# Reordering of the early FFN products against the second-half norm sums in the output-projection stage, with scheduling-only edges on TensorE

A Trainium2 kernel in Tile, reviewed for correctness before it was run.

## The reference

~~~python
import math
import jax, jax.numpy as jnp
from jax import lax
import numpy as np
D_MODEL = 1024
BATCH = 1
SEQ = 1024
DEPTH = 1
CONV_WIDTH = D_MODEL // 2
CONV_KERNEL = 31
N_HEADS = 8
HEAD_DIM = 64
ATT_WIDTH = N_HEADS * HEAD_DIM
N_BRANCH = 2
D_FF = -(-8 * D_MODEL // (3 * 256)) * 256
IN_COLS = 2 * CONV_WIDTH + 3 * ATT_WIDTH + N_BRANCH * D_MODEL
Q_BLOCK = 128
EPS = 1e-6
kernel_name = "hybrid_conformer_stickbreaking_block"
def rmsnorm(x, g):
    xf = x.astype(jnp.float32)
    y = xf * lax.rsqrt(jnp.mean(xf * xf, axis=-1, keepdims=True) + EPS)
    return (y * g.astype(jnp.float32)).astype(x.dtype)
def layernorm(x, g, b):
    xf = x.astype(jnp.float32)
    mu = jnp.mean(xf, axis=-1, keepdims=True)
    xc = xf - mu
    y = xc * lax.rsqrt(jnp.mean(xc * xc, axis=-1, keepdims=True) + EPS)
    return (y * g.astype(jnp.float32) + b.astype(jnp.float32)).astype(x.dtype)
def causal_depthwise_conv(u, w, b):
    ch = u.shape[-1]
    y = lax.conv_general_dilated(
        u, w[:, None, :].astype(u.dtype), window_strides=(1,), padding=[(CONV_KERNEL - 1, 0)],
        dimension_numbers=("NWC", "WIO", "NWC"), feature_group_count=ch)
    return y + b
def stick_breaking_attention(q, k, v):
    s_len = q.shape[1]
    scale = 1.0 / math.sqrt(q.shape[-1])
    qf = q.astype(jnp.float32) * scale
    kf = k.astype(jnp.float32)
    vf = v.astype(jnp.float32)
    outs = []
    for start in range(0, s_len, Q_BLOCK):
        end = start + Q_BLOCK
        z = jnp.einsum("bqhd,bkhd->bhqk", qf[:, start:end], kf[:, :end])
        t_idx = start + jnp.arange(Q_BLOCK)[:, None]
        s_idx = jnp.arange(end)[None, :]
        causal = s_idx < t_idx
        log_keep = jnp.where(causal, jax.nn.log_sigmoid(-z), 0.0)
        log_after = lax.cumsum(log_keep, axis=3, reverse=True) - log_keep
        a = jnp.where(causal, jnp.exp(jax.nn.log_sigmoid(z) + log_after), 0.0)
        outs.append(jnp.einsum("bhqk,bkhd->bqhd", a, vf[:, :end]))
    return jnp.concatenate(outs, axis=1).astype(q.dtype)
def hybrid_mixer(h, w_in, conv_w, conv_b, conv_ln_g, conv_ln_b, w_conv_out, w_att_out, w_o):
    b, s, _ = h.shape
    proj = h @ w_in
    glu_in, qkv, gates = jnp.split(proj, [2 * CONV_WIDTH, 2 * CONV_WIDTH + 3 * ATT_WIDTH], axis=-1)
    u_val, u_gate = jnp.split(glu_in, 2, axis=-1)
    u = u_val * jax.nn.sigmoid(u_gate)
    u = causal_depthwise_conv(u, conv_w, conv_b)
    u = jax.nn.silu(layernorm(u, conv_ln_g, conv_ln_b))
    y_conv = u @ w_conv_out
    qkv = qkv.reshape(b, s, 3, N_HEADS, HEAD_DIM)
    o = stick_breaking_attention(qkv[:, :, 0], qkv[:, :, 1], qkv[:, :, 2])
    y_att = o.reshape(b, s, ATT_WIDTH) @ w_att_out
    g_conv, g_att = jnp.split(gates, 2, axis=-1)
    merged = jax.nn.sigmoid(g_conv) * y_conv + jax.nn.sigmoid(g_att) * y_att
    return merged @ w_o
def swiglu_ffn(h, w_ffn_in, w_ffn_out):
    gate, up = jnp.split(h @ w_ffn_in, 2, axis=-1)
    return (jax.nn.silu(gate) * up) @ w_ffn_out
def _normal(k, shape, scale):
    return jax.random.normal(k, shape, jnp.float32) * scale
def setup_inputs(seed: int = 0) -> dict:
    key = jax.random.key(seed)
    ks = jax.random.split(key, 20)
    D = D_MODEL
    return {
        "x": _normal(ks[0], (BATCH, SEQ, D), 1.0),
        "c": _normal(ks[1], (BATCH, D), 1.0),
        "ada_w": _normal(ks[2], (DEPTH, D, 6 * D), D ** -0.5),
        "ada_b": _normal(ks[3], (DEPTH, 6 * D), 0.02),
        "pre_mix_g": 1.0 + _normal(ks[4], (DEPTH, D), 0.02),
        "post_mix_g": 1.0 + _normal(ks[5], (DEPTH, D), 0.02),
        "pre_ffn_g": 1.0 + _normal(ks[6], (DEPTH, D), 0.02),
        "post_ffn_g": 1.0 + _normal(ks[7], (DEPTH, D), 0.02),
        "w_in": _normal(ks[8], (DEPTH, D, IN_COLS), D ** -0.5),
        "conv_w": _normal(ks[9], (DEPTH, CONV_KERNEL, CONV_WIDTH), CONV_KERNEL ** -0.5),
        "conv_b": _normal(ks[10], (DEPTH, CONV_WIDTH), 0.02),
        "conv_ln_g": 1.0 + _normal(ks[11], (DEPTH, CONV_WIDTH), 0.02),
        "conv_ln_b": _normal(ks[12], (DEPTH, CONV_WIDTH), 0.02),
        "w_conv_out": _normal(ks[13], (DEPTH, CONV_WIDTH, D), CONV_WIDTH ** -0.5),
        "w_att_out": _normal(ks[14], (DEPTH, ATT_WIDTH, D), ATT_WIDTH ** -0.5),
        "w_o": _normal(ks[15], (DEPTH, D, D), D ** -0.5),
        "w_ffn_in": _normal(ks[16], (DEPTH, D, 2 * D_FF), D ** -0.5),
        "w_ffn_out": _normal(ks[17], (DEPTH, D_FF, D), D_FF ** -0.5),
    }
def reference(x, c, ada_w, ada_b, pre_mix_g, post_mix_g, pre_ffn_g, post_ffn_g, w_in, conv_w, conv_b,
              conv_ln_g, conv_ln_b, w_conv_out, w_att_out, w_o, w_ffn_in, w_ffn_out):
    c_act = jax.nn.silu(c)
    for l in range(DEPTH):
        mod = c_act @ ada_w[l] + ada_b[l]
        sh1, sc1, ga1, sh2, sc2, ga2 = [m[:, None, :] for m in jnp.split(mod, 6, axis=-1)]
        h = rmsnorm(x, pre_mix_g[l]) * (1.0 + sc1) + sh1
        y = hybrid_mixer(h, w_in[l], conv_w[l], conv_b[l], conv_ln_g[l], conv_ln_b[l],
                         w_conv_out[l], w_att_out[l], w_o[l])
        x = x + ga1 * rmsnorm(y, post_mix_g[l])
        h = rmsnorm(x, pre_ffn_g[l]) * (1.0 + sc2) + sh2
        y = swiglu_ffn(h, w_ffn_in[l], w_ffn_out[l])
        x = x + ga2 * rmsnorm(y, post_ffn_g[l])
    return x
_drawn_inputs = setup_inputs
def setup_inputs(seed=0):
    import zlib
    import numpy as np
    out = dict(_drawn_inputs(seed))
    spreads = {}
    factors = {'pre_mix_g': 4.644,
     'post_mix_g': 4.761,
     'pre_ffn_g': 4.712,
     'post_ffn_g': 23.298,
     'conv_b': 6.61,
     'conv_ln_g': 25.892,
     'conv_ln_b': 26.178}
    for name, (base, spread) in spreads.items():
        noise = np.random.default_rng([zlib.crc32(name.encode()), seed]).standard_normal(out[name].shape)
        drawn = base * np.exp(spread * noise) if base else spread * noise
        out[name] = __import__('jax').numpy.asarray(drawn.astype(out[name].dtype))
    for name, factor in factors.items():
        out[name] = (out[name] * factor).astype(out[name].dtype)
    return out
~~~

## The kernel before

This version passed the check below.

Parts that the change does not touch are left out, as marked.

~~~python
from collections import deque
from contextlib import ExitStack
from itertools import count
import concourse.bass as bass
import concourse.tile as tile
from concourse import mybir
from concourse._compat import with_exitstack
from concourse.masks import make_identity
F32 = mybir.dt.float32
F32R = mybir.dt.float32r
BF16 = mybir.dt.bfloat16
AF = mybir.ActivationFunctionType
ALU = mybir.AluOpType
PSUM = bass.MemoryType.PSUM
DRAM = bass.MemoryType.DRAM
P = 128
D = 1024
T = 1024
KT = D // P
CH = 512
NCH = T // CH
HD = 64
TAPS = 31
CONVT = 4
PH = 8
CG = P // PH
NG = P // CG
TM = T // PH
SH = (TAPS - 2) // PH + 2
CVT = NG * SH * P // T
FT = 22
EPS = 1e-6
NEG = -1e30
W0_AT = (1, 2, 3)
SH_DVE = (6, 7)
LATER = 100000
NPL = 2
GORDER = (0, 1, 2, 3, 4, 5, 6, 7)
NXT = 7
NWT = 4
LN_PRI = 100
LN_DVE0 = ()
LN_DVE1 = ()
SILU_POOL = (3,)
LN_AT = 0
T_AT = (1, 1, 2, 2)
SOONER = 5000
A2_AT = (0, 4, 8, 8)
EARLY = 9
CORDER = [(0, 1, 2, 3)] * 6 + [(3, 2, 1, 0)] * 2
FH = FT // 2
NH = KT // 2
GT = 5
LASTJ = 2
AHEAD = 2
FIN_AT = (8, 8)
W2_AT = tuple(range(EARLY, EARLY + FH))
W2_LATER = 100
W_S3, W_S1, W_S2, W_S4 = range(4)
C_PRE1, C_POST1, C_PRE2, C_POST2 = 0, 8, 16, 24
C_ADAB = 32
C_CB = 80
C_LNG = C_CB + CONVT * NG
C_LNB = C_LNG + CONVT
C_CCOL = C_LNB + CONVT
NVEC = C_CCOL + KT
@with_exitstack
def tile_block(ctx: ExitStack, tc: tile.TileContext, xT, vecs, crow, ada1, ada2, win, wv, wcv, wat, wo, w1, w2, cvw, out):
    nc = tc.nc
    act, dve, pool, pe = nc.scalar, nc.vector, nc.gpsimd, nc.tensor
    def mkpool(stack, name, bufs=1, **kw):
        return stack.enter_context(tc.tile_pool(name=name, bufs=bufs, reuse_waits="tile", **kw))
# ... lines 73 to 75 left out
    dp = ctx.enter_context(tc.tile_pool(name="dp", bufs=1, space=DRAM))
    x1_d = [dp.tile([P, T], F32, name=f"x1_d{k}") for k in range(KT)]
    o_d = [dp.tile([P, T], F32, name=f"o_d{k}") for k in range(4)]
    v_d = [dp.tile([NG, P, TM], F32, name=f"v_d{k}") for k in range(CONVT)]
    u_d = [dp.tile([NG, P, TM], F32, name=f"u_d{k}") for k in range(CONVT)]
    s_d = [dp.tile([P, T], F32, name=f"s_d{n}") for n in range(2 * KT)]
    t_d = [dp.tile([P, 4, 2, CH], F32, name=f"t_d{j}") for j in range(KT // 2)]
    e_d0 = [dp.tile([P, CH], F32, name=f"e_d0_{i}") for i in range(KT)]
    g_d = [dp.tile([P, 2, 2, CH], F32, name=f"g_d{k}") for k in range(FH)]
    w_d = [dp.tile([P, 4, 2, CH], F32, name=f"w_d{k}") for k in range(FH)]
    wo_d = [dp.tile([P, 2, T], F32, name=f"wo_d{n}") for n in range(KT)]
    we_d = [dp.tile([P, 2, T], F32, name=f"we_d{f}") for f in range(EARLY)]
# ... lines 88 to 90 left out
    def load(dst, src):
        nc.sync.dma_start(dst, src)
    def store(dst, src):
        nc.gpsimd.dma_start(dst, src)
    vec = small.tile([P, NVEC], F32, name="vec")
    with tc.high_priority(offset=3 * SOONER):
        load(vec, vecs)
    ident = small.tile([P, P], F32, name="ident")
    make_identity(nc, ident)
    identb = small.tile([P, P], BF16, name="identb")
    make_identity(nc, identb)
    ones = small.tile([P, P], F32, name="ones")
    pool.memset(ones, 1.0)
    zeros = small.tile([P, P], F32, name="zeros")
    pool.memset(zeros, 0.0)
    mask = small.tile([P, P], BF16, name="mask")
# ... lines 107 to 109 left out
    eps = small.tile([P, 1], F32, name="eps")
    pool.memset(eps, EPS)
    mod = small.tile([P, 48], F32, name="mod")
    scale1 = small.tile([P, KT], F32, name="scale1")
    scale2 = small.tile([P, KT], F32, name="scale2")
    gpost1 = small.tile([P, KT], F32, name="gpost1")
    gpost2 = small.tile([P, KT], F32, name="gpost2")
    def dot_c(w, cb, col, on_dve=True):
        if on_dve:
            dve.scalar_tensor_tensor(w, w, 1.0, cb, op0=ALU.mult, op1=ALU.mult, accum_out=mod[:, col:col + 1])
        else:
            pool.tensor_tensor(w, w, cb, op=ALU.mult)
            act.activation(w, w, AF.Copy, accum_out=mod[:, col:col + 1])
    def add_bias(c0, c1):
        dve.tensor_tensor(mod[:, c0:c1], mod[:, c0:c1], vec[:, C_ADAB + c0:C_ADAB + c1], op=ALU.add)
# ... lines 125 to 135 left out
    def copy_to(eng, dst, src):
        if eng is act:
            act.activation(dst, src, AF.Copy)
        else:
            eng.tensor_copy(dst, src)
    def load_w(src, name, hi_eng=act, lo_eng=pool):
        raw = wp.tile([P, T], F32, tag="wraw", name=f"{name}_raw")
        load(raw, src)
        hi = wp.tile([P, T], F32R, tag="whi", name=f"{name}_hi")
        lo = wp.tile([P, T], F32R, tag="wlo", name=f"{name}_lo")
# ... lines 146 to 148 left out
    def gemm(banks, w, a, kts, woff=0):
        (whi, wlo), (ahi, alo) = w, a
        kl = list(kts)
        n = len(kl)
        for i, k in enumerate(kl):
            cols = slice(woff + i * P, woff + (i + 1) * P)
            for s, (st, mv) in enumerate(((whi, ahi), (whi, alo), (wlo, ahi))):
                for c, bank in banks.items():
                    pe.matmul(bank, st[:, cols], mv[k][:, c * CH:(c + 1) * CH], start=(i == 0 and s == 0),
                              stop=(i == n - 1 and s == 2))
    def keep_w(dst, w):
        for i in range(2):
            store(dst[:, i], w[i].bitcast(F32))
    def kept_w(src, name):
        w = tuple(wp.tile([P, T], F32R, tag=tag, name=f"{name}_{tag}") for tag in ("whi", "wlo"))
# ... lines 164 to 172 left out
    def bank(name):
        return psm.tile([P, CH], F32, tag="main", name=name)
# ... lines 175 to 178 left out
    with ExitStack() as s0:
        p0 = mkpool(s0, "p0")
        ps0 = mkpool(s0, "ps0", space=PSUM)
        def sq_tile0(name):
            return p0.tile([P, T], F32, tag="sq", name=name, bufs=2)
        cb = sgp.tile([P, D], F32, name="cb", bufs=1)
        aws, xs, w0s = {}, [], []
        with tc.high_priority(offset=2 * SOONER):
            for k in range(KT):
                xk = p0.tile([P, T], F32, name=f"x{k}")
# ... lines 189 to 191 left out
        def load_ada(k):
            aws[k] = p0.tile([P, 2, D], F32, tag="ada_w", name=f"ada_w{k}", bufs=5)
            load(aws[k], ada1[k])
        pvar = [ps0.tile([P, CH], F32, tag="pvar", name=f"pvar{c}", bufs=2) for c in range(NCH)]
        psh = ps0.tile([P, KT], F32, name="psh")
        rstd = p0.tile([P, T], F32, name="rstd0")
        csil = small.tile([P, KT], F32, name="csil")
        sc1 = small.tile([P, KT], F32, name="sc1")
# ... lines 200 to 203 left out
        with tc.high_priority(offset=SOONER):
# ... lines 205 to 209 left out
            for k in range(KT):
                if k == 0:
                    act.activation(rstd, xs[k], AF.Square)
                else:
                    sq = sq_tile0(f"sq{k}")
                    act.activation(sq, xs[k], AF.Square)
                    dve.tensor_tensor(rstd, rstd, sq, op=ALU.add)
            csig = sq_tile0("csig")
            act.activation(csig, cb, AF.Sigmoid, bias=0.0, scale=1.0)
            dve.tensor_tensor(cb, cb, csig, op=ALU.mult)
            warm = small.tile([P, 1], F32, name="warm")
            act.activation(warm, csig[:, 0:1], AF.Abs_reciprocal_sqrt, bias=eps, scale=0.0)
            for c in range(NCH):
                pe.matmul(pvar[c], ones, rstd[:, c * CH:(c + 1) * CH], start=True, stop=True)
        with tc.high_priority(offset=2 * SOONER):
            for c in range(NCH):
                m, a = (p0.tile([P, CH], F32, tag="nr", name=f"nr{c}{i}", bufs=4) for i in range(2))
                rstd_from(rstd[:, c * CH:(c + 1) * CH], m, a, pvar[c], D)
        q0b = banks2("pq0")
        k0b = {0: bank("pk0_0"), 1: psv.tile([P, CH], F32, tag="av", name="pk0_1")}
        gg0b = {c: ps0.tile([P, CH], F32, tag="pvar", name=f"pgg0_{c}", bufs=2) for c in range(NCH)}
        def gemm_k(banks, w, k):
            cols = slice(k * P, (k + 1) * P)
            for s, (st, mv) in enumerate(((0, 0), (0, 1), (1, 0))):
                for c, bank_ in banks.items():
                    pe.matmul(bank_, w[st][:, cols], h[mv][k][:, c * CH:(c + 1) * CH], start=(k == 0 and s == 0),
                              stop=(k == KT - 1 and s == 2))
        for k in range(KT):
            with tc.high_priority(offset=SOONER):
# ... lines 239 to 242 left out
                else:
                    for kt in range(KT):
                        pe.matmul(psh[:, k:k + 1], aws[k][:, 0, kt * P:(kt + 1) * P], csil[:, kt:kt + 1],
                                  start=(kt == 0), stop=(kt == KT - 1))
                    act.activation(shift, psh[:, k:k + 1], AF.Identity, bias=vec[:, C_ADAB + k:C_ADAB + k + 1],
# ... lines 248 to 253 left out
                hi, lo = (hp.tile([P, T], F32R, tag="act", name=f"{nm}{k}") for nm in ("hhi", "hlo"))
# ... lines 255 to 261 left out
        for c in range(NCH):
            sg = sgp.tile([P, CH], F32, tag="sg", name=f"sg0_{c}", bufs=2)
# ... lines 264 to 266 left out
    HK = KT // 2
    GPAIRS = GORDER[:KT - NPL]
    PLAIN = [2 * i + q for i in GORDER[KT - NPL:] for q in range(2)]
    B0 = {}
    def w_op(name, src, hi_eng, lo_eng):
        t = wp.tile([P, 2, CH], F32R, tag=("whi", "wlo")[next(uid) % 2], name=name)
# ... lines 273 to 275 left out
    def prod0(bank_, w, b):
        for j in range(HK):
            cols = slice(j * P, (j + 1) * P)
            if b[0] == "T":
                mvs = B0[b, j][:, 0], B0[b, j][:, 1]
            else:
                k = j + (HK if b in ("B21", "B22") else 0)
                cs = slice(CH, T) if b == "B22" else slice(0, CH)
                mvs = hhi[k][:, cs], hlo[k][:, cs]
            for s, (st, mv) in enumerate(((0, 0), (0, 1), (1, 0))):
                pe.matmul(bank_, w[st][:, cols], mvs[mv], start=(j == 0 and s == 0),
                          stop=(j == HK - 1 and s == 2))
    with ExitStack() as sC:
        pc = mkpool(sC, "pc")
        with ExitStack() as sA:
# ... lines 291 to 293 left out
            def glu(ct):
                u = pc.tile([P, T], F32, tag="u", name=f"u{ct}", bufs=1)
# ... lines 296 to 301 left out
                for c in range(NCH if ct else 0):
                    sg = sgp.tile([P, CH], F32, tag="sg", name=f"sg{ct}_{c}", bufs=2)
# ... lines 304 to 308 left out
                for c in range(NCH):
                    ms = slice(c * (CH // PH), (c + 1) * (CH // PH))
                    vr, sr = (t.rearrange("p (m r) -> p m r", r=PH) for t in (vb[c], sgs[c]))
                    dve.tensor_tensor(u_mr[:, ms], vr, sr, op=ALU.mult)
                load(channels(v_d[ct]), u)
            def conv(ct):
                ph = pc.tile([P, NG, SH - 1 + TM], F32, tag="ph", name=f"ph{ct}", bufs=1)
# ... lines 316 to 318 left out
                for hf in range(2):
                    cv = bank(f"pcv{ct}_{hf}")
                    o = sgp.tile([P, NG // 2, TM], F32, tag="sg", name=f"co{ct}_{hf}", bufs=2)
                    for gi in range(NG // 2):
                        g = hf * (NG // 2) + gi
                        for d in range(SH):
                            n, at = divmod((g * SH + d) * P, T)
                            if n == len(wts):
                                wts.append(wp.tile([P, T], F32, tag="wraw", name=f"cvw{ct}_{n}"))
# ... lines 328 to 335 left out
            def v_half(hf):
                w = [load_w(wv[hf, g], f"wv{hf}_{g}", act, pool if hf else dve) for g in range(2)]
                tiles = []
                for tb in range(KT):
                    if tb % 2 == 0:
                        vslot = pa.tile([P, 2, 4, 2, HD], F32R, tag="vst", name=f"vst{hf}_{tb}", bufs=4)
# ... lines 342 to 355 left out
            def qk_pair(p):
                qs = [pc.tile([P, T], F32R, tag="qst", name=f"qst{p}_{i}", bufs=3) for i in range(2)]
                ks = [pc.tile([P, T], F32R, tag="kst", name=f"kst{p}_{i}", bufs=3) for i in range(2)]
                kl = [pc.tile([P, T], F32R, tag="klo", name=f"klo{p}_{i}", bufs=3) for i in range(2)]
                A, B = slice(0, HD), slice(HD, P)
# ... lines 361 to 386 left out
            def head(p, hh, qst, kst, klo, vts, oT):
# ... lines 388 to 393 left out
                for ci, c in enumerate(order):
                    if ci % 2 == 0:
                        av = psv.tile([P, CH], F32, tag="av", name=f"av{tag}_{c}")
# ... lines 397 to 399 left out
                    for sc in range(nsc - 1, -1, -1):
                        probs = []
                        for i in (2 * c, 2 * c + 1):
                            W = P * (i + 1)
                            if i not in kaps:
                                kaps[i] = pa.tile([P, T], F32, tag="kap", name=f"ka{tag}_{i}", bufs=2)
# ... lines 406 to 408 left out
                            beta = pa.tile([P, CH], F32, tag="beta", name=f"be{tag}_{i}_{sc}", bufs=4)
                            tcols = slice(i * P, (i + 1) * P)
                            z = psz.tile([P, CH], F32, tag="z", name=f"z{tag}_{i}_{sc}")
# ... lines 412 to 427 left out
                        for jp in range(min(c, 2 * sc + 1), 2 * sc - 1, -1):
                            tr = pst.tile([P, CH], F32, tag="tr", name=f"tr{tag}_{c}_{jp}")
# ... lines 430 to 436 left out
                            ahi = pa.tile([P, CH], F32R, tag="ahi", name=f"ahi{tag}_{c}_{jp}", bufs=2)
                            alo = pa.tile([P, CH], F32R, tag="alo", name=f"alo{tag}_{c}_{jp}", bufs=2)
# ... lines 439 to 450 left out
            def attend(p, qk, vts):
                qs, ks, kl = qk
                oT = pa.tile([P, T], F32, tag="oT", name=f"oT{p}", bufs=1)
                nxt = None
                for hh in range(2):
                    with tc.high_priority(offset=SOONER):
                        head(p, hh, qs[hh], ks[hh], kl[hh], vts, oT)
                    if hh == 0 and p < 3:
                        nxt = qk_pair(p + 1)
                with tc.high_priority(offset=SOONER):
# ... lines 461 to 463 left out
            def ada2_dots(n):
                for _ in range(n):
                    col = a2.popleft()
                    w = pa.tile([P, D], F32, tag="aw", name=f"ada2_{col}", bufs=2)
                    load(w, ada2[col - 2 * KT])
                    dot_c(w, cb, col)
            def t_ops(p):
                for j in range(HK):
                    if T_AT[j] != p:
                        continue
                    f = [wp.tile([P, T], F32, tag="wraw", name=f"f{q}_{j}") for q in range(2)]
                    dve.tensor_tensor(f[0], hhi[j], hlo[j], op=ALU.add)
                    dve.tensor_tensor(f[1], hhi[HK + j], hlo[HK + j], op=ALU.add)
                    b11, b12, b21, b22 = f[0][:, :CH], f[0][:, CH:], f[1][:, :CH], f[1][:, CH:]
                    dve.tensor_tensor(b11, b12, b11, op=ALU.subtract)
# ... lines 479 to 481 left out
                    for q, src in enumerate((b11, b12, b21, b22)):
                        o = wp.tile([P, 2, CH], F32R, tag=("whi", "wlo")[q % 2], name=f"fo{q}_{j}")
# ... lines 484 to 498 left out
            for n in PLAIN:
                gb = banks2(f"pg{n}")
                gemm(gb, load_w(win[20 + n], f"wg{n}"), h, range(KT))
                for c in range(NCH):
                    sg = sgp.tile([P, CH], F32, tag="sg", name=f"sg{n}_{c}", bufs=2)
# ... lines 504 to 511 left out
            for i in GPAIRS:
                raw = wp.tile([P, T], F32, tag="wraw", name=f"ew{i}")
                load(raw, win[20 + 2 * i])
                e = [sgp.tile([P, CH], F32, tag="sg", name=f"ee{q}_{i}", bufs=2) for q in range(2)]
                k1 = bank(f"k1_{i}")
                prod0(k1, w_op(f"a11_{i}", raw[:, :CH], act, pool), "B11")
                act.activation(e[0], k1, AF.Copy)
                load(e_d0[i], e[0])
                k2 = bank(f"k2_{i}")
                prod0(k2, w_op(f"a12_{i}", raw[:, CH:], act, pool), "B21")
                dve.tensor_tensor(e[1], k2, e[0], op=ALU.add)
                act.activation(e[1], e[1], AF.Sigmoid, bias=0.0, scale=1.0)
                load(s_d[2 * i][:, :CH], e[1])
    sV.close()
    with ExitStack() as sG:
        pg = mkpool(sG, "pg")
        psg = mkpool(sG, "psg", 4, space=PSUM)
        def ot(name, dt=F32):
            return pg.tile([P, 2, CH], dt, tag="op", name=name, bufs=16)
        def xt(name):
            return pg.tile([P, CH], F32, tag="x", name=name, bufs=NXT)
        def st(name):
            return pg.tile([P, CH], F32, tag="s", name=name, bufs=NWT)
        uidg = count()
        def bkg(name):
            if next(uidg) % 7 in (1, 4, 6):
                return bank(name)
            return psg.tile([P, CH], F32, tag="m", name=name)
# ... lines 540 to 546 left out
        for b, q in (("T2", 3), ("T3", 1), ("T4", 2), ("T1", 0)):
            for j in range(HK):
                t = ot(f"{b}o_{j}", F32R)
                load(t.bitcast(F32), t_d[j][:, q])
                B0[b, j] = t
        pairs, p1s = {}, {}
        def pair_load(i):
            wg = wp.tile([P, T], F32, tag="wraw", name=f"gw{i}a")
            load(wg, win[20 + 2 * i])
            wu = wp.tile([P, T], F32, tag="wraw", name=f"gw{i}b")
# ... lines 557 to 563 left out
        def other_five(i):
            wg, wu = pairs[i]
            p1 = p1s[i]
            a11, a12, a21, a22 = wg[:, :CH], wg[:, CH:], wu[:, :CH], wu[:, CH:]
            s1, s2, s3 = (st(f"g{nm}_{i}") for nm in ("s1", "s2", "s3"))
            v, w_, c21 = xt(f"gv_{i}"), xt(f"gw_{i}"), xt(f"gc_{i}")
            dve.tensor_tensor(s1, a21, a22, op=ALU.add)
# ... lines 571 to 595 left out
        def split_r(src, names, hi_eng, lo_eng):
            hi, lo = (hp.tile([P, T], F32R, tag="act", name=nm) for nm in names)
# ... lines 598 to 600 left out
        def ln_all():
            for ct in range(CONVT):
                t = hp.tile([P, T], F32, tag="act", name=f"cr{ct}")
                load(t, channels(u_d[ct]))
                cacc.append(t)
            for c in range(NCH):
                cs = slice(c * CH, (c + 1) * CH)
                la, lm, ls = (hp.tile([P, 2, CH], F32, tag="act", name=f"l{nm}{c}") for nm in "ams")
                s0_, s1_, mean = la[:, 0], la[:, 1], lm[:, 0]
# ... lines 610 to 613 left out
                pm = psg.tile([P, CH], F32, tag="ln", name=f"lnm{c}", bufs=1)
                pe.matmul(pm, ones, s0_, start=True, stop=True)
                act.activation(mean, pm, AF.Copy, bias=0.0, scale=1.0 / 512)
                for ct in range(CONVT):
                    dve.tensor_tensor(cacc[ct][:, cs], cacc[ct][:, cs], mean, op=ALU.subtract)
# ... lines 619 to 623 left out
                pvv = psg.tile([P, CH], F32, tag="ln", name=f"lnv{c}", bufs=1)
                pe.matmul(pvv, ones, s1_, start=True, stop=True)
                rstd_from(s0_, lm[:, 1], s1_, pvv, 512)
                for ct in range(CONVT):
                    dve.tensor_tensor(cacc[ct][:, cs], cacc[ct][:, cs], s0_, op=ALU.mult)
            for ct in range(CONVT):
# ... lines 630 to 632 left out
                sg = hp.tile([P, T], F32, tag="act", name=f"csig{ct}")
                act.activation(sg, a, AF.Sigmoid, bias=0.0, scale=1.0)
                o = hp.tile([P, T], F32, tag="act", name=f"csil{ct}")
# ... lines 636 to 639 left out
        def y_conv(n):
# ... lines 641 to 646 left out
            for c in range(NCH):
                cs = slice(c * CH, (c + 1) * CH)
                dve.tensor_tensor(y[:, cs], yb[c], y[:, cs], op=ALU.mult)
            yc.append(y)
        pair_load(GPAIRS[0])
        for q, i in enumerate(GPAIRS):
            if q + 1 < len(GPAIRS):
                pair_load(GPAIRS[q + 1])
# ... lines 655 to 662 left out
        for n in range(KT):
            y_conv(n)
            keep_w(we_d[n], load_w(w1[n], f"we{n}", act, dve))
        ohi, olo = [], []
        for p in range(4):
            of = wp.tile([P, T], F32, tag="wraw", name=f"of{p}")
# ... lines 669 to 675 left out
        for n in range(KT):
# ... lines 677 to 682 left out
            for c in range(NCH):
                cs = slice(c * CH, (c + 1) * CH)
                load(sg[c], s_d[8 + n][:, cs])
                dve.tensor_tensor(sg[c], yb[c], sg[c], op=ALU.mult)
# ... lines 687 to 694 left out
    def op_tile(name):
        nops[0] += 1
        if nops[0] <= 12:
            return po_.tile([P, 2, CH], F32R, tag="op", name=name, bufs=12)
        return hp.tile([P, 2, CH], F32R, tag="act", name=name)
# ... lines 700 to 704 left out
    HK = KT // 2
    B = {}
    e_d = [dp.tile([P, 2, CH], F32, name=f"e_d{f}") for f in range(EARLY)]
# ... lines 708 to 710 left out
    def vt(name, dt=F32):
        return pv.tile([P, CH], dt, tag="v", name=name)
    def dbank(name):
        return psd.tile([P, CH], F32, tag="main", name=name)
    if True:
        def rstd_tile(name, ps_sum):
            r = vt(name)
            m, a = (vt(f"{name}{i}") for i in "ma")
            rstd_from(r, m, a, ps_sum, D)
            return r
        h2 = {}
        def w_o(c):
            ys = []
            acc = vt(f"ysum{c}")
            for n in range(KT):
                yb = dbank(f"pwo{c}_{n}")
                if c == 0:
                    w = load_w(wo[n], f"wo{n}", act, dve)
                    keep_w(wo_d[n], w)
                else:
                    w = kept_w(wo_d[n], f"wok{n}")
                gemm({c: yb}, w, (mhi, mlo), range(KT))
                if c == 0 and n == KT // 2:
                    keep_w(we_d[KT], load_w(w1[KT], f"we{KT}", act, dve))
                y = vt(f"y{c}_{n}")
                act.activation(y, yb, AF.Identity, bias=0.0, scale=gpost1[:, n:n + 1])
                if n == 0:
                    act.activation(acc, yb, AF.Square)
                else:
                    sq = vt(f"ysq{c}_{n}")
                    act.activation(sq, yb, AF.Square)
                    dve.tensor_tensor(acc, acc, sq, op=ALU.add)
                ys.append(y)
            return ys, acc
        def mid(c, ys, acc):
            cs = slice(c * CH, (c + 1) * CH)
            psq = dbank(f"psq{c}")
            pe.matmul(psq, ones, acc, start=True, stop=True)
            rs = rstd_tile(f"yrs{c}", psq)
            acc2 = vt(f"xsum{c}") if c == 0 else None
            psx = dbank(f"psx{c}")
            for n in range(KT):
                y = ys[n]
                if n % 2 == 0:
                    xr2 = po_.tile([P, 2, CH], F32, tag="op", name=f"xr{c}_{n}", bufs=12)
# ... lines 756 to 758 left out
                dve.tensor_tensor(y, y, xr, op=ALU.add)
                store(x1_d[n][:, cs], y)
                if c == 0 and n == 0:
                    act.activation(acc2, y, AF.Square)
                else:
                    if c == 0:
                        sq = vt(f"xsq{c}_{n}")
                    else:
                        if n % 2 == 0:
                            sq2 = hp.tile([P, 2, CH], F32, tag="act", name=f"xsq{c}_{n}")
                        sq = sq2[:, n % 2]
                    act.activation(sq, y, AF.Square)
                    if c == 0:
                        dve.tensor_tensor(acc2, acc2, sq, op=ALU.add)
                    else:
                        pe.matmul(psx, ones, sq, start=(n == 0), stop=(n == KT - 1))
            if c == 0:
                pe.matmul(psx, ones, acc2, start=True, stop=True)
            rs2 = rstd_tile(f"xrs{c}", psx)
            for n in (0, 4, 1, 5, 2, 6, 3, 7):
                y = ys[n]
                dve.tensor_tensor(y, y, rs2, op=ALU.mult)
                act.activation(y, y, AF.Identity, bias=mod[:, 24 + n:25 + n], scale=scale2[:, n:n + 1])
                h2[n, c] = y
                if c == 0:
                    B[("B11" if n < HK else "B21"), n % HK] = make_op(f"b{n}_0", y, dve, dve)
        mid(0, *w_o(0))
        y1 = w_o(1)
        with tc.high_priority(offset=300):
            mid(1, *y1)
        for f in range(EARLY):
            wf = kept_w(we_d[f], f"wek{f}")
            e = [vt(f"e{f}_{i}") for i in range(2)]
            for i, bn in enumerate(("B11", "B21")):
                kb = dbank(f"ke{f}_{i}")
                for j in range(HK):
                    cols = slice(i * CH + j * P, i * CH + (j + 1) * P)
                    t = B[bn, j]
                    for q, (st, mv) in enumerate(((0, 0), (0, 1), (1, 0))):
                        pe.matmul(kb, wf[st][:, cols], t[:, mv], start=(j == 0 and q == 0),
                                  stop=(j == HK - 1 and q == 2))
                if i == 0:
                    act.activation(e[0], kb, AF.Copy)
                else:
                    dve.tensor_tensor(e[1], kb, e[0], op=ALU.add)
                store(e_d[f][:, i], e[i])
        with tc.high_priority(offset=600):
            for j in range(HK):
                b11, b12, b21, b22 = h2[j, 0], h2[j, 1], h2[HK + j, 0], h2[HK + j, 1]
                t2 = vt(f"t2_{j}")
                dve.tensor_tensor(b11, b12, b11, op=ALU.subtract)
                dve.tensor_tensor(t2, b22, b11, op=ALU.subtract)
                dve.tensor_tensor(b21, b21, t2, op=ALU.subtract)
                B["T2", j] = make_op(f"t2_{j}o", t2, act, dve)
        with tc.high_priority(offset=500):
            for j in range(HK):
                B["T1", j] = make_op(f"t1_{j}o", h2[j, 0], act, dve)
        with tc.high_priority(offset=200):
            for j in range(HK):
                b12, b22 = h2[j, 1], h2[HK + j, 1]
                dve.tensor_tensor(b12, b22, b12, op=ALU.subtract)
                B["T3", j] = make_op(f"t3_{j}o", b12, act, dve)
        for j in range(HK):
            B["B22", j] = make_op(f"b22_{j}", h2[HK + j, 1], act, dve)
        for j in range(HK):
            B["T4", j] = make_op(f"t4_{j}o", h2[HK + j, 0], act, dve)
    if True:
        def w_op(name, src, hi_eng, lo_eng):
            t = wp.tile([P, 2, CH], F32R, tag=("whi", "wlo")[next(uid) % 2], name=name)
            copy_to(hi_eng, t[:, 0], src)
            lo_eng.tensor_tensor(t[:, 1], src, t[:, 0], op=ALU.subtract)
            return t[:, 0], t[:, 1]
        def prod(bank_, w, b, first=True):
            hi, lo = w
            for j in range(HK):
                cols = slice(j * P, (j + 1) * P)
                t = B[b, j]
                for s, (st, mv) in enumerate(((hi, 0), (hi, 1), (lo, 0))):
                    pe.matmul(bank_, st[:, cols], t[:, mv], start=(first and j == 0 and s == 0),
                              stop=(j == HK - 1 and s == 2), skip_group_check=not first)
        def w2_forms(j):
            a11, a12, a21, a22 = (vt(f"w2r{q}_{j}") for q in range(4))
            for q, t in enumerate((a11, a12, a21, a22)):
                load(t, w2[j][:, q])
            def put(i, src):
                hi, lo = (vt(f"w2{nm}_{j}_{i}", F32R) for nm in "hl")
                copy_to(act, hi, src)
                dve.tensor_tensor(lo, src, hi, op=ALU.subtract)
                for q, t in enumerate((hi, lo)):
                    store(w_d[j][:, i, q], t.bitcast(F32))
            dve.tensor_tensor(a22, a21, a22, op=ALU.add)
            put(W_S1, a22)
# ... lines 851 to 856 left out
        for f in range(FT):
            wg = wp.tile([P, T], F32, tag="wraw", name=f"w1g{f}")
            load(wg, w1[f])
            wu = wp.tile([P, T], F32, tag="wraw", name=f"w1u{f}")
            load(wu, w1[FT + f])
            a11, a12, a21, a22 = wg[:, :CH], wg[:, CH:], wu[:, :CH], wu[:, CH:]
            def bk(nm):
                return dbank(f"{nm}_{f}")
            early = f < EARLY
            if early:
                s2 = vt(f"s2_{f}")
                with tc.high_priority(offset=1000 if f == 0 else 0):
                    dve.tensor_tensor(a11, a11, a21, op=ALU.subtract)
# ... lines 870 to 874 left out
            ka, kc = bk("ka"), bk("kc")
            p1 = vt(f"p1_{f}")
            sil0 = vt(f"sil0_{f}")
            if early:
                load(p1, e_d[f][:, 0])
                load(sil0, e_d[f][:, 1])
            else:
                prod(ka, w_op(f"a11_{f}", a11, act, dve), "B11")
                act.activation(p1, ka, AF.Copy)
                kb = bk("kb")
                prod(kb, w_op(f"a12_{f}", a12, act, dve), "B21")
                dve.tensor_tensor(sil0, kb, p1, op=ALU.add)
            act.activation(sil0, sil0, AF.Silu, bias=0.0, scale=1.0)
            def take(dst, src):
                if early:
                    dve.tensor_tensor(dst, src, p1, op=ALU.add)
                else:
                    act.activation(dst, src, AF.Copy)
            if not early:
                s1 = vt(f"s1_{f}")
                dve.tensor_tensor(s1, a21, a22, op=ALU.add)
                s2 = vt(f"s2_{f}")
                dve.tensor_tensor(s2, s1, a11, op=ALU.subtract)
                s2o = w_op(f"s2o_{f}", s2, act, dve)
            prod(ka, s2o, "T2", early)
            u2 = vt(f"u2_{f}")
            take(u2, ka)
            if not early:
                s1o = w_op(f"s1o_{f}", s1, act, dve)
            prod(kc, s1o, "T1")
            w_ = vt(f"w_{f}")
            take(w_, kc)
            if not early:
                s3 = vt(f"s3_{f}")
                dve.tensor_tensor(s3, a11, a21, op=ALU.subtract)
            prod(ka, w_op(f"s3o_{f}", s3, act, dve), "T3", False)
# ... lines 911 to 916 left out
            dve.tensor_tensor(w_, w_, u2, op=ALU.mult)
            store(g_d[f % FH][:, f // FH, 1], w_)
            prod(ka, w_op(f"a22_{f}", a22, act, dve), "T4", False)
            if early:
                dve.tensor_tensor(p1, ka, p1, op=ALU.add)
                dve.tensor_tensor(sil0, p1, sil0, op=ALU.mult)
            else:
                dve.tensor_tensor(sil0, ka, sil0, op=ALU.mult)
            store(g_d[f % FH][:, f // FH, 0], sil0)
            if f in W2_AT:
                with tc.high_priority(offset=-W2_LATER):
                    w2_forms(W2_AT.index(f))
    sD.close()
    with ExitStack() as sG:
        pg = mkpool(sG, "pg")
        psg = mkpool(sG, "psg", 4, space=PSUM)
        def g_tile(name):
            return po_.tile([P, 2, CH], F32, tag="op", name=name, bufs=12)
        def h_tile(name, dt=F32):
            return hp.tile([P, 2, CH], dt, tag="act", name=name)
        def x_tile(name):
            return pg.tile([P, 2, CH], F32, tag="xr", name=name, bufs=4)
        def bank(name):
            return psg.tile([P, CH], F32, tag="main", name=name)
        def op2(name, src, hi_eng, lo_eng, t=None):
            if t is None:
                t = pg.tile([P, 2, CH], F32R, tag="gt", name=name, bufs=GT)
# ... lines 944 to 946 left out
        def wop2(name, src, hi_eng, lo_eng):
            t = wp.tile([P, 2, CH], F32R, tag=("whi", "wlo")[next(uid) % 2], name=name)
# ... lines 949 to 951 left out
        ka = [psg.tile([P, CH], F32, tag="ka", name=f"ka_{n}") for n in range(NH)]
        def mm(dst, w, g, n, first, last, more=False):
            cols = slice(n * P, (n + 1) * P)
            for s, (st, mv) in enumerate(((0, 0), (0, 1), (1, 0))):
                pe.matmul(dst, w[st][:, cols], g[mv], start=first and s == 0, stop=last and s == 2,
                          skip_group_check=more)
        ahead = deque()
        def pull(n):
            while todo and len(ahead) < n:
                fn, j = todo.popleft()
                ahead.append(fn(j))
        def sweep(name, prep, first, kc=None):
            bks = [ka, kc or [bank(f"{name}_{n}") for n in range(NH)]]
            kept = []
            for j in range(FH):
                pull(1 + AHEAD)
                ops = prep(j, ahead.popleft())
                if j < FH - LASTJ:
                    for i in range(2):
                        for n in range(NH):
                            mm(bks[i][n], *ops[i], n, first[i] and j == 0, False, not first[i])
                else:
                    kept.append(ops)
            pull(AHEAD)
            for i in range(2):
                for n in range(NH):
                    for jj, ops in enumerate(kept):
                        mm(bks[i][n], *ops[i], n, False, jj == LASTJ - 1, not first[i])
            return bks[1]
# ... lines 981 to 984 left out
        X = [g_tile(f"X{j}") for j in range(FH)]
        Y = [h_tile(f"Y{j}") for j in range(FH)]
        T4 = []
        def w_ready(j, i):
            t = wp.tile([P, 2, CH], F32R, tag=("whi", "wlo")[next(uid) % 2], name=f"w2f{i}_{j}")
            load(t.bitcast(F32), w_d[j][:, i])
            return t[:, 0], t[:, 1]
        def load1(j):
            x = X[j]
            w = wp.tile([P, 2, CH], F32, tag="wraw", name=f"wa_{j}")
# ... lines 995 to 1024 left out
        def load4(j):
            w = wp.tile([P, 2, CH], F32, tag="wraw", name=f"wd_{j}")
# ... lines 1027 to 1036 left out
        def sq_tile(name):
            return po_.tile([P, CH], F32, tag="wt", name=name, bufs=3)
        def sum_sq(name, ys):
            acc = pg.tile([P, CH], F32, tag="acc", name=name, bufs=2)
            for n, y in enumerate(ys):
                if n == 0:
                    act.activation(acc, y, AF.Square)
                else:
                    sq = sq_tile(f"{name}_{n}")
                    act.activation(sq, y, AF.Square)
                    add(dve, acc, acc, sq)
            return acc
        def finish(c, h, ps_sum, yy, last=None):
            n = ps_sum.shape[-1]
            cols = slice(h * n, (h + 1) * n)
            dcols = slice(c * CH + h * n, c * CH + (h + 1) * n)
            rs = pg.tile([P, CH], F32, tag="rs", name=f"frs{c}{h}", bufs=2)[:, :n]
            m, a = (sq_tile(f"frs{c}{h}{i}")[:, :n] for i in "ma")
            rstd_from(rs, m, a, ps_sum, D)
            for m in range(4):
                xr = xrs[c, m]
                y = ytile[yy[m // 2], m % 2]
                for i in range(2):
                    yi = y[:, i, cols]
                    if c == 0 and m < 2:
                        dve.tensor_tensor(yi, yi, rs, op=ALU.mult)
                    else:
                        src = last[2 * (m - 2) + i][:, cols] if last else yi
                        dve.scalar_tensor_tensor(yi, src, gpost2[:, 2 * m + i:2 * m + i + 1], rs, op0=ALU.mult,
                                                 op1=ALU.mult)
                    add(dve, yi, yi, xr[:, i, cols])
                load(out[2 * m:2 * m + 2, :, dcols].rearrange("n p t -> p n t"), y[:, :, cols])
        xrs = {}
        def load_x1(c, alloc):
# ... lines 1071 to 1075 left out
        c11_d = dp.tile([P, NH, CH], F32, name="c11_d")
        c12 = out_tiles("c12", (h_tile, h_tile))
        c22 = out_tiles("c22", (h_tile, g_tile))
        b2 = sweep("pa", prep1, (True, True))
        c11 = out_tiles("c11", (x_tile, x_tile))
        for n in range(NH):
            act.activation(c11[n], ka[n], AF.Copy)
        for n in range(NH):
            add(dve, c11[n], b2[n], c11[n])
# ... lines 1085 to 1098 left out
        W = CH // 2
# ... lines 1100 to 1146 left out
def kernel(**inputs):
# ... lines 1148 to 1190 left out
    for name, arr in host.items():
        arr = np.ascontiguousarray(arr)
        arrays[f"in_{name}_dram"] = arr
        args.append(nc.dram_tensor(f"in_{name}_dram", arr.shape, mybir.dt.from_np(arr.dtype), kind="ExternalInput").ap())
    args.append(nc.dram_tensor("out_0_dram", (KT, P, T), F32, kind="ExternalOutput").ap())
# ... lines 1196 to 1201 left out
~~~

## The change

The second half of the mid-block norm is a long chain: square sum, rstd, residual add, squares, second square sum. TensorE has little to do while it runs, although the early first-layer FFN products on `B11` and `B21` need only first-half data. The change traces those products after the operand forms, so that the forms come first. It also adds a no-sync edge from a table, `SUM_AT`, so that a norm-sum matmul is issued behind a chosen early product and TensorE is filled in the meantime.

~~~diff
--- before.py
+++ after.py
@@ -43,8 +43,9 @@
 LN_DVE1 = ()
 SILU_POOL = (3,)
 LN_AT = 0
 T_AT = (1, 1, 2, 2)
+SUM_AT = {0: ((1, 0),)}
 SOONER = 5000
 A2_AT = (0, 4, 8, 8)
 EARLY = 9
 CORDER = [(0, 1, 2, 3)] * 6 + [(3, 2, 1, 0)] * 2
@@ -718,8 +719,12 @@
             m, a = (vt(f"{name}{i}") for i in "ma")
             rstd_from(r, m, a, ps_sum, D)
             return r
         h2 = {}
+        sums = {}
+        def behind(ins, other):
+            tc.add_manual_dep(ins.ins, other.ins.name, mybir.DependencyInfo(
+                mybir.DependencyClass.NoSync, mybir.DependencyReason.SCHED_ONLY), reason="issue order")
         def w_o(c):
             ys = []
             acc = vt(f"ysum{c}")
             for n in range(KT):
@@ -744,9 +749,9 @@
             return ys, acc
         def mid(c, ys, acc):
             cs = slice(c * CH, (c + 1) * CH)
             psq = dbank(f"psq{c}")
-            pe.matmul(psq, ones, acc, start=True, stop=True)
+            sums[c, -1] = pe.matmul(psq, ones, acc, start=True, stop=True)
             rs = rstd_tile(f"yrs{c}", psq)
             acc2 = vt(f"xsum{c}") if c == 0 else None
             psx = dbank(f"psx{c}")
             for n in range(KT):
@@ -770,9 +775,9 @@
                     act.activation(sq, y, AF.Square)
                     if c == 0:
                         dve.tensor_tensor(acc2, acc2, sq, op=ALU.add)
                     else:
-                        pe.matmul(psx, ones, sq, start=(n == 0), stop=(n == KT - 1))
+                        sums[c, n] = pe.matmul(psx, ones, sq, start=(n == 0), stop=(n == KT - 1))
             if c == 0:
                 pe.matmul(psx, ones, acc2, start=True, stop=True)
             rs2 = rstd_tile(f"xrs{c}", psx)
             for n in (0, 4, 1, 5, 2, 6, 3, 7):
@@ -785,24 +790,8 @@
         mid(0, *w_o(0))
         y1 = w_o(1)
         with tc.high_priority(offset=300):
             mid(1, *y1)
-        for f in range(EARLY):
-            wf = kept_w(we_d[f], f"wek{f}")
-            e = [vt(f"e{f}_{i}") for i in range(2)]
-            for i, bn in enumerate(("B11", "B21")):
-                kb = dbank(f"ke{f}_{i}")
-                for j in range(HK):
-                    cols = slice(i * CH + j * P, i * CH + (j + 1) * P)
-                    t = B[bn, j]
-                    for q, (st, mv) in enumerate(((0, 0), (0, 1), (1, 0))):
-                        pe.matmul(kb, wf[st][:, cols], t[:, mv], start=(j == 0 and q == 0),
-                                  stop=(j == HK - 1 and q == 2))
-                if i == 0:
-                    act.activation(e[0], kb, AF.Copy)
-                else:
-                    dve.tensor_tensor(e[1], kb, e[0], op=ALU.add)
-                store(e_d[f][:, i], e[i])
         with tc.high_priority(offset=600):
             for j in range(HK):
                 b11, b12, b21, b22 = h2[j, 0], h2[j, 1], h2[HK + j, 0], h2[HK + j, 1]
                 t2 = vt(f"t2_{j}")
@@ -821,8 +810,26 @@
         for j in range(HK):
             B["B22", j] = make_op(f"b22_{j}", h2[HK + j, 1], act, dve)
         for j in range(HK):
             B["T4", j] = make_op(f"t4_{j}o", h2[HK + j, 0], act, dve)
+        for f in range(EARLY):
+            wf = kept_w(we_d[f], f"wek{f}")
+            e = [vt(f"e{f}_{i}") for i in range(2)]
+            for i, bn in enumerate(("B11", "B21")):
+                kb = dbank(f"ke{f}_{i}")
+                for j in range(HK):
+                    cols = slice(i * CH + j * P, i * CH + (j + 1) * P)
+                    t = B[bn, j]
+                    for q, (st, mv) in enumerate(((0, 0), (0, 1), (1, 0))):
+                        last = pe.matmul(kb, wf[st][:, cols], t[:, mv], start=(j == 0 and q == 0),
+                                  stop=(j == HK - 1 and q == 2))
+                if i == 0:
+                    act.activation(e[0], kb, AF.Copy)
+                else:
+                    dve.tensor_tensor(e[1], kb, e[0], op=ALU.add)
+                store(e_d[f][:, i], e[i])
+                for ins in SUM_AT.get(2 * f + i, ()):
+                    behind(sums[ins], last)
     if True:
         def w_op(name, src, hi_eng, lo_eng):
             t = wp.tile([P, 2, CH], F32R, tag=("whi", "wlo")[next(uid) % 2], name=name)
             copy_to(hi_eng, t[:, 0], src)
~~~

## The check

The check is the build for the chip, then a run in the instruction-level simulator with its race detector on. The run must end, and the outputs must be finite and agree with the reference within bounds. The ways it can end:

A. it passes
B. a data race: two accesses to the same memory (SBUF, PSUM or DRAM) that nothing orders, a PSUM bank conflict among them
C. a semaphore race: a wait that different increments can meet, or an increment or clear that is not ordered with a wait and can change what the wait sees
D. deadlock or hang: instructions wait on each other for ever, whether the build finds the cycle, the simulator stops, or the run times out
E. NaN or inf turns up in an output or on the way
F. wrong values: finite, but they differ from the reference by more than the check allows
G. a read of memory that was never written or still holds another tile's data, or an access out of bounds
H. the build refuses the kernel: no space, an operand or instruction that the hardware rules do not allow, or a check of the builder such as low-precision accumulation
I. the chip stops the program with an error

## The review, before the run

**Arithmetic.** The moved loop is textually the same apart from `last = pe.matmul(...)` and the two added lines that call `behind(sums[ins], last)`. It reads `we_d[f]`, `B["B11", j]` and `B["B21", j]`, and writes `e_d[f]`. None of the operand forms it now follows writes those. `B11` and `B21` are separate operand tiles made in `mid(0)`, so the in-place subtractions on `h2[j, 0]` do not touch them. Values and dtypes are unchanged.

**PSUM groups.** `psx1` is one accumulation group over n = 0..7 with `start=(n == 0)`. `ke0_0` is a 12-matmul group in another bank: 4 values of j times 3 passes. Each output is [128, 512] F32, which is one whole bank, so interleaving the groups cannot clear one another's written-bits.

**Synchronisation.** The new edge is `NoSync` between two TensorE instructions. It changes issue order only and replaces no semaphore. Data waits are still derived from the accesses, so no race is visible.

**SBUF tags.**
- `e{f}_{i}` shares tag "v" with `t2_j` and is now first written after all four `t2_j`. Those need `mid(1)` to finish.
- The last matmul of `ke0_0` does not need `e0_0`. It needs only a bank, `wek0` and the `B11` operands, so tag "v" closes no cycle with the new edge.
- `wek0` follows the `wok` weights of `w_o(1)` in tags "whi" and "wlo", and those drain without `psx1`.
- The operand forms keep their own order in "op" and "act".

**PSUM tag order.** `psx` and `kb` both come from `dbank`, that is `psd.tile([P, CH], F32, tag="main", name=name)`. A tile takes its slot at its first write, and the tiles of one tag are first written in program order. The relevant order is `pwo1_0` to `pwo1_7`, `psq1`, `psx1`, `ke0_0`, `ke0_1`, and so on. `mid(1, *y1)` is still traced before the early loop, both before and after the change.

**The new edge.** `SUM_AT = {0: ((1, 0),)}` fires at `2 * f + i == 0`, so f = 0 and i = 0. It calls `behind(sums[1, 0], last)`, where `last` is the twelfth matmul of `ke0_0`. In `behind` the dependent instruction comes first and the one it follows second, so `sums[1, 0]` must be issued after the last matmul of `ke0_0`.

`sums[1, 0]` is the n = 0 matmul in `sums[c, n] = pe.matmul(psx, ones, sq, start=(n == 0), ...)`. For c = 1 that is the first write of `psx1`, the instruction that takes its slot. The two orders therefore close a loop:

1. `ke0_0` cannot be first written until `psx1` has been first written, by tag order.
2. The first write of `psx1` is `sums[1, 0]`.
3. `sums[1, 0]` waits for the twelfth matmul of `ke0_0`.
4. That matmul follows the first write of `ke0_0`, which is step 1.

The number of free banks does not help. The block is the order of allocation, so an empty bank is of no use to `ke0_0` while `psx1` stands ahead of it. `tc.high_priority(offset=300)` changes priorities, not this order.

An edge on `sums[1, 1]` or later would not have this fault within the tag, because `psx1` would already hold its bank. Moving the loop later leaves `psx1` ahead of `ke0_0`, so it does not help.

Once the other ready work is exhausted, the scheduler should find no instruction that can proceed and report a deadlock during the build.

**Least trusted place.** It is the pairing of `SUM_AT`'s entry `(1, 0)` with the shared "main" tag. The remaining doubt is whether the manual edge is read in the other direction, or whether tag order yields to it. In either case the change would be harmless.

Chances: A 8, B 1, C 1, D 84, E 0, F 1, G 1, H 4, I 0.

Forecast: D.

## The result

The version deadlocked.

~~~text
DeadlockException: Deadlock detected!
Tile w1u1_7672 (needed by I-7673, InstDMACopy from kernel.py::93) is waiting for a slot of tag 'wraw' of pool 'wp' (bufs=3); all of that tag's slots are held by w1g0_7567, w1g1_7670, w1u0_7569.
Tile wek3_whi_7351 (needed by I-7353, InstDMACopy from kernel.py::93) is waiting for a slot of tag 'whi' of pool 'wp' (bufs=3); all of that tag's slots are held by wek0_whi_7243, wek1_whi_7279, wek2_whi_7315.
Tile wek3_wlo_7352 (needed by I-7354, InstDMACopy from kernel.py::93) is waiting for a slot of tag 'wlo' of pool 'wp' (bufs=3); all of that tag's slots are held by wek0_wlo_7244, wek1_wlo_7280, wek2_wlo_7316.
If the tiles on a line above must be live at the same time, raise bufs= for their tag or give some of them another tag.
  line 1203, in kernel: with tile.TileContext(nc, schedule_with_timeline_sim=True) as tc:
~~~

## The repair

A later version passed the same check. Against the failing version:

~~~diff
--- before.py
+++ after.py
@@ -38,19 +38,19 @@
 GORDER = (0, 1, 2, 3, 4, 5, 6, 7)
 NXT = 7
 NWT = 4
 LN_PRI = 100
 LN_DVE0 = ()
 LN_DVE1 = ()
 SILU_POOL = (3,)
 LN_AT = 0
 T_AT = (1, 1, 2, 2)
-SUM_AT = {0: ((1, 0),)}
+SUM_AT = {1: ((1, 7),)}
 SOONER = 5000
 A2_AT = (0, 4, 8, 8)
 EARLY = 9
 CORDER = [(0, 1, 2, 3)] * 6 + [(3, 2, 1, 0)] * 2
 FH = FT // 2
 NH = KT // 2
 GT = 5
 LASTJ = 2
 AHEAD = 2
~~~

## Why

**The lines.** `SUM_AT = {0: ((1, 0),)}` and, in the early loop, `behind(sums[ins], last)`. At f = 0, i = 0 the key `2 * f + i` is 0. The call makes `sums[1, 0]` wait for `last`, the twelfth matmul of `ke0_0` (4 values of j times 3 passes).

**Code order.** `mid(1, *y1)` comes first. There `sums[c, n] = pe.matmul(psx, ones, sq, start=(n == 0), ...)` at c = 1, n = 0 is the first write of the bank `psx1`. After it come the operand forms, then the early loop with `ke0_0`, then the main FFN loop with `w1g0`, `w1u0` and so on. The new edge therefore makes an earlier-traced instruction wait for a later-traced one.

**The cycle.** `psx1` and `ke0_0` both come from `dbank`, under tag "main". A tile takes its slot at its first write, and tiles of one tag are first written in code order. So:

1. `ke0_0` may not be first written before `psx1`.
2. `psx1` is first written by `sums[1, 0]`.
3. `sums[1, 0]` waits for the last matmul of `ke0_0`.

A free bank does not break this.

**How the message follows.** The tool names downstream waits, not the cycle.
- `wek0`, loaded first in the early loop, is released after the matmuls of `ke0_0` and `ke0_1`. Those never run, so `wek0`, `wek1` and `wek2` (f = 0, 1, 2) fill the three slots of "whi" and "wlo". `wek3` (f = 3), later in code, waits for them.
- In the main loop `w1g0`, `w1u0` and `w1g1` hold "wraw" and `w1u1` (f = 1) waits. Their readers include the `w_op` copies, whose operand tiles take slots of "whi" and "wlo" behind `wek3` in code order. The products of those operands also write "main" banks behind `ke0_0` and need operand forms that depend on `mid(1)`.
- "main" is not among the listed full tags. That fits a block by order rather than by a shortage of banks. The advice to raise `bufs=` would not reach the cause (not run).

**The repair.** Its one line is `SUM_AT = {1: ((1, 7),)}`.
- By the same reasoning, the change from `(1, 0)` to `(1, 7)` is what cures it (not run alone). `sums[1, 7]` is the last matmul of the `psx1` group, so n = 0 can take the bank freely, and `ke0_0` and `ke0_1` may then be written.
- The key 1 moves the point from the end of `ke0_0` to the end of `ke0_1`. By the argument above it would not help alone, because `ke0_1` is also behind `psx1` (not run).
- The edge still exists and still holds back the final sum, so this is not a silenced check.

The repaired order has a demand of its own. `e0_0` stands behind the four `t2_j` in tag "v", and those need `rs2`, hence `sums[1, 7]`. The bank of `ke0_0` therefore cannot be drained before `ke0_1` is done, and three "main" banks must be live at once. The passing run implies that they were available.

**Not involved.** The later place of the early loop stays in the passing version. The entries `sums[c, -1]` are used by no edge.

**Not settled.** No tool line names `psx1`, `ke0_0` or the edge. The slot count of "main" lies in lines left out. The two numbers of the repair were not tried apart.

## On a chip

The builder objects: the exception comes while the kernel is built, at `with tile.TileContext(...)`, so no program reaches a chip. The cycle joins a scheduling-only edge to the builder's slot order. The two groups write separate banks, so nothing shown suggests that issuing `ke0_0` before `psx1` would harm a chip by itself; this rests on the code and the tool message.

## The review in hindsight

The forecast and the mechanism were right. The deciding step was to put `psx1` and `ke0_0` in first-write order under the shared "main" tag, and then to notice that `sums[1, 0]` is the very instruction that takes the `psx1` slot. The review also stated that "an edge on `sums[1, 1]` or later would not have this fault within the tag", which the repair's `(1, 7)` bears out. It also said that moving the loop later leaves `psx1` ahead of `ke0_0`; the passing version keeps that place.

It did not say which tags the tool would print. The printed ones, "wraw", "whi" and "wlo", are where work piled up behind the blocked products.

The deadlock speaks against its doubt about the direction of the edge, though no tool line names the edge. With the opposite direction, `last` behind `sums[1, 0]`, the edge would agree with code order and close no such loop.

## What to carry to other kernels

When a manual ordering edge makes an earlier instruction wait for a later one, check whether the earlier one is the first write of its tile and whether the later one writes a tile of the same pool and tag that is first written after it in code. If both hold, the edge and the tag's first-write order form a cycle, whatever the number of slots. Hanging the edge on a later write of the earlier tile avoids that cycle, but then count the slots that must be live together. Read a list of full tags in a deadlock report as possible consequences, and look for a blocked tile whose own tag is not on the list.
